# A change to a kernel

A Trainium2 kernel in Tile. Each change is traced through the code before it is run; then its result is given, and at the end why.

## The inputs

From the reference program:

~~~python
D_MODEL = 1024
BATCH = 1
SEQ = 256
DEPTH = 2
GRID_W = 64
CTX_LEN = 256
HEAD_DIM = 64
A_Q_HEADS = 6
A_KV_HEADS = 2
B_HEADS = 6
C_GROUPS = 4
C_WIDTH = C_GROUPS * HEAD_DIM
A_Q_W = A_Q_HEADS * HEAD_DIM
A_KV_W = A_KV_HEADS * HEAD_DIM
B_W = B_HEADS * HEAD_DIM
Q_W = A_Q_W + B_W
KV_W = 2 * A_KV_W + 2 * B_W
MIX_W = A_Q_W + B_W + C_WIDTH
PROJ_W = Q_W + KV_W + 3 * C_WIDTH
PROJ_SPLIT = (A_Q_W, Q_W, Q_W + KV_W, Q_W + KV_W + C_WIDTH, Q_W + KV_W + 2 * C_WIDTH)
KV_SPLIT = (A_KV_W, 2 * A_KV_W, 2 * A_KV_W + B_W)
Q_BLOCK = 128
WIN_R = 8
WIN_C = 16
ROPE_FREQS = HEAD_DIM // 4
ROPE_THETA = 10000.0
CONV_W = 3
FFN_DIM = 2816
N_MOD = 9
EPS = 1e-6
SSD_D_INNER = D_MODEL
SSD_HEADDIM = 64
SSD_HEADS = SSD_D_INNER // SSD_HEADDIM
SSD_GROUPS = 2
SSD_STATE = 128
SSD_CONV = 5
SSD_CHUNK = 128
MLSTM_D = D_MODEL
MLSTM_HEADS = 8
MLSTM_HEADDIM = MLSTM_D // MLSTM_HEADS
MLSTM_CHUNK = 128
GLA_HEADS = 4
GLA_DK = D_MODEL // 2
GLA_DV = D_MODEL
GLA_RANK = 16
GLA_TAU = 16.0
def setup_inputs(seed=0):
    out = dict(first_inputs(seed))
    for name, value in second_inputs(seed + 1).items():
        if name != "x":
            out[name + "_2"] = value
    return out
def setup_inputs(seed=0):
    import zlib
    import numpy as np
    out = dict(_drawn_inputs(seed))
    spreads = {}
    factors = {'qk_g': 7.938, 'rpb': 8.0, 'ab_ig_bias_2': 8.0}
    for name, (base, spread) in spreads.items():
        noise = np.random.default_rng([zlib.crc32(name.encode()), seed]).standard_normal(out[name].shape)
        drawn = base * np.exp(spread * noise) if base else spread * noise
        out[name] = jnp.asarray(drawn.astype(out[name].dtype))
    for name, factor in factors.items():
        out[name] = (out[name] * factor).astype(out[name].dtype)
    return out
~~~

## The kernel

This version passes the check below. Parts that the changes do not touch are left out, as marked.

~~~python
from contextlib import nullcontext
from itertools import chain, islice
import concourse.bass as bass
from concourse import mybir
F32 = mybir.dt.float32
F32R = mybir.dt.float32r
ALU = mybir.AluOpType
ACTF = mybir.ActivationFunctionType
AXX = mybir.AxisListType.X
NFF = 22
NEG = -1.0e30
VEC = {}
# ... lines 13 to 45 left out
TPB = 8
# ... lines 47 to 52 left out
class Weights:
    def __init__(self, B, src, nblocks):
        self.B, self.src, self.nb = B, src, nblocks
        self.dma_at = 0
        self.split_at = 0
        self.parts = {}
        self.raws = {}
        self.pos = 0
        self.aside = 0
        self.held = False
        self.alone = False
        self.place = {}
        self.share = 0
    def _dma(self):
        nc = self.B.nc
        if self.dma_at < self.nb:
            with self.B.tc.high_priority() if self.dma_at >= self.B.EARLY else nullcontext():
                r = self.B.wraw.tile([128, TPB * 128], F32, tag="raw", name="raw")
# ... lines 71 to 73 left out
    def _split(self, urgent=True):
        nc = self.B.nc
        b = self.split_at
        if b < self.nb:
# ... lines 78 to 80 left out
            with self.B.tc.high_priority() if urgent and b >= self.B.EARLY else nullcontext():
                aside = self.aside > 0
                eng = nc.gpsimd if aside or self.share and b % self.share == 0 else nc.vector
                self.aside = max(0, self.aside - 1)
                pool, w, tags, kw = self.place.pop(b, (self.B.wsp, TPB * 128, ("whi", "wlo"), {}))
                self.parts[b] = []
                for o in range(0, TPB * 128, w):
                    if len(tags) == 1:
                        x = pool.tile([128, 2 * w], F32R, tag=tags[0], name="w", **kw)
                        hi, lo = x[:, 0:w], x[:, w:2 * w]
                    else:
                        hi, lo = [pool.tile([128, w], F32R, tag=x, name="w", **kw) for x in tags]
                    ri = r[:, o:o + w]
                    if aside and self.alone:
                        nc.gpsimd.tensor_tensor(out=hi, in0=ri, in1=self.B.zero.to_broadcast([128, w]), op=ALU.add)
                    else:
                        nc.scalar.activation(out=hi, in_=ri, func=ACTF.Copy)
                    eng.tensor_tensor(out=lo, in0=ri, in1=hi.bitcast(F32), op=ALU.subtract)
                    self.parts[b] += [(hi, lo, j) for j in range(w // 128)]
            self.split_at += 1
            self._dma()
    def go_on(self, aside):
        if self.held:
            self.held = False
            self.aside = aside
            while self.split_at <= min((self.pos - 1) // TPB + self.B.LOOK, self.nb - 1):
                self._split(False)
    def take(self, n=1):
        b, i = divmod(self.pos, TPB)
        assert i + n <= TPB
        if i == 0:
            while self.split_at <= min(b if self.held else b + self.B.LOOK, self.nb - 1):
                self._split()
            self.parts.pop(b - 1, None)
        self.pos += n
        hi, lo, j = self.parts[b][i]
        return hi[:, j * 128:(j + n) * 128], lo[:, j * 128:(j + n) * 128]
    def to(self, b):
# ... lines 119 to 125 stand in the diff
    FILL = [2] * 12 + [1] * 12
    CUT = (1, 3, 5)
    MMB = 5
    SMB = 3
    def __init__(self, tc, A, nblocks):
        self.tc, self.nc, self.A = tc, tc.nc, A
        self.nblocks = nblocks
        self.evn = 0
        self.later = None
        self.last = False
        self.rn = {}
    def v(self, name, i=0, n=1):
        o = VEC[name][0] + i
        return self.vec[:, o:o + n]
    def mm3(self, ps, w, x, first, last):
        mm = self.nc.tensor.matmul
        mm(ps, w[0], x[0], start=first, stop=False)
        mm(ps, w[0], x[1], start=False, stop=False)
        mm(ps, w[1], x[0], start=False, stop=last)
    def mm3t(self, ps, x, w, first, last):
        mm = self.nc.tensor.matmul
        mm(ps, x[0], w[0], start=first, stop=False)
        mm(ps, x[0], w[1], start=False, stop=False)
        mm(ps, x[1], w[0], start=False, stop=last)
    def psum(self, name="mm"):
        return self.ps.tile([128, 512], F32, tag="mm", name=name)
    def psmall(self, name="sm"):
        return self.ps.tile([128, 512], F32, tag="sm", bufs=self.SMB, name=name)
    def act(self, out, in_, func=ACTF.Copy, **kw):
        self.nc.scalar.activation(out=out, in_=in_, func=func, **kw)
# ... lines 156 to 161 left out
    def ts(self, out, a, s1, s2, op0, op1=None):
        if op1 is None:
# ... lines 164 to 168 left out
    def parts(self, pool, w, tag, name, bufs=None):
        kw = {} if bufs is None else {"bufs": bufs}
        return (pool.tile([128, w], F32R, tag=tag, name=name + "h", **kw),
                pool.tile([128, w], F32R, tag=tag, name=name + "l", **kw))
    def split(self, pool, src, w, tag, name, bufs=None, hi="act", lo="dve"):
# ... lines 174 to 189 left out
    def rstd(self, src, n, shape, bias=None):
        t = self.sml.tile(shape, F32, tag="rs%d" % shape[1], bufs=4, name="rs")
        self.act(t, src, ACTF.Sqrt, scale=1.0 / n, bias=self.eps[:shape[0], :] if bias is None else bias)
# ... lines 193 to 218 left out
    def normed(self, pool, t):
        if t == 3:
            g = self.tmp.tile([128, 2, 512], F32, tag="G", bufs=1, name="hn")
            return g[:, 0], g[:, 1]
        p, tag, bufs = (self.tmp, "y2", 2) if t == 2 else (self.tmp, "t", 2) if pool is not self.p1 else (pool, "hn", 4)
        return [p.tile([128, 512], F32, tag=tag, bufs=bufs, name="hn") for _ in range(2)]
    def wide(self, pool, name):
        if self.wp is not None:
            pool, tag, bufs = self.wp
            return pool.tile([128, 512], F32, tag=tag, bufs=bufs, name=name)
        return pool.tile([128, 512], F32, tag="ck", name=name)
    by_act = False
    wp = None
    up = None
    def ht(self, t):
        return self.hl[:, t, :] if t < 2 else self.hc[:, t - 2, :]
    def pre(self, pool, T, A, shift, by=None, need=None, urgent=0):
        nc = self.nc
        nt = T // 128
        by = nt if by is None else by
        us = {}
        for t0 in range(0, nt, by):
            ts = range(t0, t0 + by)
            hn = {}
            for t in ts:
                h = self.ht(t)
                r = self.rn.pop(t) if t in self.rn else self.rms_rows(h)
                hn[t] = self.normed(pool, t - t0)
                with self.tc.high_priority():
                    for i in range(2):
# ... lines 249 to 255 stand in the diff
                    us[c] = self.parts(pool, T, "ck", "u")
                with self.tc.high_priority() if t0 < urgent else nullcontext():
                    p = self.psmall("tr")
                    x = None if shift is None else self.tmp.tile([128, 512], F32, tag="t", bufs=2, name="ux")
                    for t in ts:
                        nc.tensor.transpose(p[:, t * 128:(t + 1) * 128],
                                            hn[t][c // 4][:, (c % 4) * 128:(c % 4 + 1) * 128], self.ident)
                    for t in range(t0, t0 + by, 2):
                        o = slice(t * 128, min(t + 2, t0 + by) * 128)
                        if shift is None:
                            self.scaled(us[c], p, A(c, t // 2), o)
                        else:
                            self.act(x[:, o], p[:, o], ACTF.Identity, scale=A(c, t // 2), bias=shift(c, t // 2))
                    o = slice(t0 * 128, (t0 + by) * 128)
                    if shift is not None:
                        self.cp(us[c][0][:, o], x[:, o])
                        self.tt(us[c][1][:, o], x[:, o], us[c][0][:, o].bitcast(F32), ALU.subtract)
                yield us[c], o
    def pre1(self, pool, l, k, T, by=None, need=None):
        if self.later is not None:
            us, self.later = chain(self.begun, self.later), None
            return us
        return self.pre(pool, T, lambda c, s: self.Am[l][:, k, c, s:s + 1],
                        lambda c, s: self.mod[l][:, k * 24 + c, s:s + 1], by, need, 0 if k == 1 else 2)
    def follow(self, nxt):
        if nxt is not None:
            self.later = self.pre1(self.p1, *nxt, 512, 2)
    def pre2(self, l, k):
        return self.pre(self.up, 256, lambda c, s: self.v("ng2", (l * 4 + k) * 8 + c), None, 1, urgent=2)
    def gain_rows(self, rows):
        g = self.tmp.tile([128, 2, 512], F32, tag="G", bufs=1, name="G")
# ... lines 287 to 294 left out
    def gain2(self, l, k):
        return lambda c, s: self.v("ng2", (l * 4 + k) * 8 + c)
    def out_tile(self, pool, p, g, t, i, yg, ss):
        y = self.wide(pool, "yg") if i == 0 else self.tmp.tile([128, 512], F32, tag="y2", bufs=2, name="y2")
        x = self.new_ss()
        self.act(y, p, ACTF.Square, accum_out=x)
        if i == 0:
            ss[t] = self.half_bias(x)
        else:
            ss[t] = x, ss[t]
        self.tt(y, p, g, ALU.mult)
        yg[t, i] = y
    def out_rest(self, yg, ss, t, both):
        r = self.rstd(ss[t][0], 1024.0, [128, 1], bias=ss[t][1])
        h = self.ht(t)
        for i in range(2):
            o = slice(i * 512, (i + 1) * 512)
            self.stt(h[:, o], yg[t, i], r, h[:, o], ALU.mult, ALU.add)
            if self.last:
                (self.nc.sync, self.nc.scalar)[i].dma_start(out=self.A["out"][:, t, o], in_=h[:, o])
        if self.last:
            return
        self.rn[t] = self.rms_rows(h, both)
    def out_half(self, pool, ps, xs, i, G, yg, ss, tail):
        n = len(xs)
        m = tail * i
        for k in range(n - m):
            w = self.W.take(4)
            for t, p in enumerate(ps):
                self.mm3t(p, self.tok(xs[k], t), w, k == 0, k == n - 1)
# ... lines 325 to 333 stand in the diff
                if t == 3 and self.later is not None:
                    self.begun = list(islice(self.later, self.AHEAD))
                for k in range(m):
                    self.mm3t(p, self.tok(xs[n - m + k], t), ws[k], n - m + k == 0, k == m - 1)
            self.out_tile(pool, p, g[:, t // 2, :], t, i, yg, ss)
            if i == 1:
# ... lines 340 to 351 stand in the diff
                    self.mm3t(po[t, i], self.tok(xs[k], t), w, k == 0, False)
                yield
# ... lines 354 to 369 stand in the diff
            for i in range(2):
                for k in range(4):
                    self.mm3t(po[t, i], self.tok(xs[k], t), ws[k][i], False, k == 3)
                self.out_tile(pool, po[t, i], g[:, i], t, i, yg, ss)
            self.out_rest(yg, ss, t, t == 0)
    def out256(self, pool, xs, G, places):
        po = {}
        for _ in self.out_main(po, xs, len(xs), places):
            pass
        self.out_tail(pool, po, xs[-4:], G)
    def tok(self, x, t):
# ... lines 381 to 388 stand in the diff
        for b in range(end - 4, end):
            self.W.place[b] = self.halves()
        for i in range(2):
            self.out_half(pool, [self.psum("po") for _ in range(4)], xs, i, G, yg, ss, 8)
    def group(self, us, n, T, halves=False):
        ps = [self.psum("gp") if i < self.MMB else self.psmall("gp") for i in range(n)]
        u, ws = [], []
# ... lines 396 to 402 stand in the diff
                u.append(x)
                ws.append([self.W.take() for _ in range(n)])
# ... lines 405 to 416 stand in the diff
        for m, (x, o) in enumerate(us):
            t, c = divmod(m, 8)
            if m == 0:
                self.W.to(b + 4)
            if m == 8:
                self.W.go_on(0)
            if t == 0:
                u.append(x)
                ws.append(self.W.take(4))
            self.mm3t(ps[t], self.tok(x, t), ws[c], c == 0, c == 7)
            if c == 7:
                y = self.tmp.tile([128, 512], F32, tag="y2", bufs=2, name="gy")
                self.evac(y, ps[t])
                for i in range(4):
                    o = (i % 2) * 256 + t * 128
                    self.nc.tensor.transpose(pT[i // 2][:, o:o + 128], y[:, i * 128:(i + 1) * 128], self.ident)
        return [pT[i // 2][:, (i % 2) * 256:(i % 2) * 256 + 256] for i in range(4)], u
    def proj(self, u, T):
        p = self.psum("pj")
        for c in range(8):
            self.mm3(p[:, :T], self.W.take(), (u[c][0][:, :T], u[c][1][:, :T]), c == 0, c == 7)
        return p
    def proj_tm(self, u, nt):
        ps = [self.psum("tm") for _ in range(nt)]
        for c, x in enumerate(u):
            w = self.W.take(4)
            for t in range(nt):
                self.mm3t(ps[t], self.tok(x, t), w, c == 0, c == 7)
        return ps
    def ada_loads(self):
        self.adaw = []
        for c in range(8):
            ws = [self.p1.tile([128, 512], F32, tag="ck", name="adaw") for _ in range(4)]
# ... lines 450 to 478 left out
    def ada_dve(self, m):
# ... lines 480 to 482 left out
        for b in range(2):
            for i in range(2):
                w = self.p1.tile([128, 512], F32, tag="hn", bufs=4, name="adaw")
# ... lines 486 to 490 left out
                        op1=ALU.mult, accum_out=q[:, i, b, s:s + 1])
        self.tt(m, q[:, 0], q[:, 1], ALU.add)
    def ada(self, n):
        nc = self.nc
        for _ in range(n):
            if self.ada_at >= 72:
                return
            l, at = divmod(self.ada_at, 36)
            j = ADA[2 * at]
            dj = ADA[2 * at + 1] - j
            m = self.mod[l][:, j:j + dj + 1:dj, :]
            two = lambda name, i, d: self.v(name, i, d + 1)[:, ::d].unsqueeze(2).to_broadcast([128, 2, 2])
            if self.ada_at < 8:
                with self.tc.high_priority() if self.ada_at not in (1, 2) else nullcontext():
                    self.ada_pe(m)
            else:
                self.ada_dve(m)
            self.ada_at += 1
            self.tt(m, m, two("bada", l * 72 + j, dj), ALU.add)
            i, c = divmod(j, 8)
            kk, r = divmod(i, 3)
            if r == 0:
                self.ts(self.Am[l][:, kk, c, :], m[:, 1, :], 1.0, self.v("ng", (l * 6 + 2 * kk) * 8 + c), ALU.add,
                        ALU.mult)
            else:
                self.stt(self.Gm[l][:, kk, c:c + 2, :], m, 0.5 if kk != 1 else 1.0,
                         two("ng", (l * 6 + 2 * kk + 1) * 8 + c, 1), ALU.mult, ALU.mult)
    def ada_to(self, n):
        self.ada(max(0, n - self.ada_at))
    def ffn1(self, l, j, T, end=0, NG=3, need=None, nxt=None):
# ... lines 521 to 527 stand in the diff
        if self.ada_at == 8:
            self.c_rows()
        start = self.ada_at
        s = []
        for m in range(NFF):
            pg, pu = [ps.pop(0) if ps else self.proj(u, T) for _ in range(2)]
            t = self.tmp.tile([128, 512], F32, tag="t", bufs=2, name="sg")
            self.act(t[:, :T], pg[:, :T], ACTF.Silu)
            self.tt(t[:, :T], t[:, :T], pu[:, :T], ALU.mult)
            s.append(self.split(pool, t[:, :T], T, "ck", "s"))
            self.ada_to(start + -(-(end - start) * (m + 1) // NFF))
        self.preload(ACTF.Sqrt, s[-1][0][:, 0:1].bitcast(F32))
        self.ada_to(end)
        self.follow(nxt)
        if T == 256:
            self.out256(pool, s, self.gain1(l, k), [self.halves() for _ in range(4)])
        else:
            self.out512(pool, s, self.gain1(l, k))
    def acst(self, name):
        o, w = ACST[name]
        return self.ac[:, o:o + w]
    def mcst(self, name):
        o, w = MCST[name]
        return self.mc[:, o:o + w]
    def gcst(self, name):
        o, w = GCST[name]
        return self.gc[:, o:o + w]
    def scores(self, pool, q, kz, t, bias):
        nc = self.nc
        nk, k0 = (512, 0) if t < 2 else (256, 256)
        Ps = []
        sm = self.sml.tile([128, 2], F32, tag="smx", bufs=6, name="smx")
        for a in range(2):
# ... lines 561 to 564 left out
            if bias is not None and t < 2:
# ... lines 566 to 568 left out
            P = pool.tile([128, 512], F32, tag="ck", name="P")
# ... lines 570 to 580 left out
            x = pool.tile([128, 512], F32, tag="ck", name="PT")
# ... lines 582 to 592 left out
    def attn(self, l, last, end, nxt=None):
# ... lines 594 to 596 left out
        pool = self.p1
# ... lines 598 to 601 left out
        kz = [[pool.tile([128, 512], F32R, tag="ck", name="kz") for a in range(3)]
              for i in range(3)]
# ... lines 604 to 612 left out
                y = pool.tile([128, 512], F32R, tag="ck", name="qs")
# ... lines 614 to 618 left out
        gps, u = self.group(self.pre1(pool, l, 1, 512, 2), 3, 512, True)
        for j in range(2):
            keys(kz[1 + j], gps[1 + j])
        vt = []
        for p in self.proj_tm(u, 4):
            t = pool.tile([128, 512], F32, tag="ck", name="vt")
# ... lines 625 to 629 left out
        def half(T):
            p = self.psum("pj")
            for c in range(8):
                self.mm3(p[:, :T], self.W.take(), (u[c][0][:, :T], u[c][1][:, :T]), c == 0, c == 7)
# ... lines 634 to 653 left out
            cx = pool.tile([128, 512], F32, tag="ck", name="cx")
# ... lines 655 to 657 left out
            z = pool.tile([128, 512], F32, tag="ck", name="cz")
# ... lines 659 to 681 left out
        def sums(j):
            T = 512 if j == 0 else Tq
            p = gps[0] if j == 0 else self.proj(u, T)
            x = pool.tile([128, 512], F32, tag="ck", name="qk")
            self.act(x[:, :T], p[:, :T])
            s = self.tmp.tile([128, 512], F32, tag="jk", bufs=1, name="sqh")
            self.act(s[:, :T], p[:, :T], ACTF.Square)
            n = 2 * (T // 128)
            p1 = self.psmall("hs")
            for t in range(T // 128):
                nc.tensor.matmul(p1[:, 2 * t:2 * t + 2], s[:, t * 128:(t + 1) * 128], self.blk,
                                 start=True, stop=True)
            qk.append((x, T, self.rstd(p1[:, :n], 64.0, [128, n])))
        def norm(j):
            x, T, r = qk[j]
            n = T // 128
            p2 = self.psmall("hb")
            rr = self.tmp.tile([128, 512], F32, tag="t", bufs=2, name="rr")
            self.cp(rr[:, :T].rearrange("p (a b) -> p a b", b=64),
# ... lines 701 to 703 left out
            self.stt(x[:, :T], x[:, :T], self.v("qkg", 2 * l + 1) if j == 0 else g8, p2[:, :T], ALU.mult, ALU.mult)
# ... lines 705 to 731 left out
        oh = []
        def finish(step, r):
            j, t, vc, o = step
            yield from self.values(pool, r, vt, vc, o[:, t * 128:(t + 1) * 128])
            if t == nt - 1:
# ... lines 737 to 739 left out
                oh.append(self.split(pool, pf[:, :Tq], Tq, "ck", "o"))
        before = []
        for i in range(6 * nt + self.DEEP):
# ... lines 743 to 745 left out
                    o = pool.tile([128, 512], F32, tag="ck", name="ot")
                if j < 3:
                    q, k, bt, vc = qa[j], kz[0], None, 0
                else:
                    while j - 3 not in heads:
                        fill(1)
                    q, k, bt = heads[j - 3]
                    vc = 128 + 128 * (j - 3)
                sc = self.scores(pool, q, k, t, bt)
                before.append(finish((j, t, vc, o), sc))
                if i == 1 and last:
                    b0 = self.sml.tile([128, 1], F32, tag="b0", name="b0")
                    self.ts(b0, sc[1][:, 0:1], 0.0, None, ALU.mult)
                    self.act(self.av, self.v("alog", 0, 32), ACTF.Exp, bias=b0)
                if t == nt - 1:
                    done.add(j - 3)
                if i == 6 * nt - 1:
                    self.preload(ACTF.Sqrt, sc[1][:, 1:2])
            n = self.FILL[i * 24 // (6 * nt)] * 4 // nt if i < 6 * nt else 0
            fill(n // 2)
            if i % 2 == 0 and self.ada_at < end:
                self.ada(1)
            if i >= self.DEEP:
                f = before.pop(0)
                next(f)
                fill(n - n // 2)
                next(f, None)
            else:
                fill(n - n // 2)
        fill(99)
        oh = oc + oh
        self.ada_to(end)
        self.follow(nxt)
        if last:
            self.out256(pool, oh, self.gain1(l, 1), [self.halves() for _ in range(4)])
        else:
            self.out512(pool, oh, self.gain1(l, 1))
    def ffn2(self, l):
# ... lines 784 to 790 stand in the diff
                for b in range(2):
                    p = ps[2 * m + b] if m < 2 else self.proj(u, 256)
                    c = pool.tile([128, 256], F32, tag="cv", bufs=6, name="cv")
                    ch = b * NFF + m
                    wv = lambda i: self.v("fcw", (l * 3 + i) * 44 + ch)
                    self.act(c, p[:, :256], ACTF.Identity, scale=wv(1), bias=self.v("fcb", l * 44 + ch))
                    self.stt(c[:, 1:], p[:, 0:255], wv(0), c[:, 1:], ALU.mult, ALU.add)
                    self.stt(c[:, 0:255], p[:, 1:256], wv(2), c[:, 0:255], ALU.mult, ALU.add)
                    cs.append(c)
                self.act(cs[0], cs[0], ACTF.Gelu_apprx_tanh)
                self.tt(cs[0], cs[0], cs[1], ALU.mult)
                s.append(self.split(pool, cs[0], 256, "ck", "s"))
            self.preload(ACTF.Sqrt, s[-1][0][:, 0:1].bitcast(F32))
            self.out256(pool, s, self.gain2(l, 3), [wx] * 4)
        self.wp = None
    def to_features(self, tms, gain, c, x, t0=0):
        p = self.psmall("tf")
        o = slice(t0 * 128, (t0 + len(tms)) * 128)
        for t, y in enumerate(tms):
            self.nc.tensor.transpose(p[:, (t0 + t) * 128:(t0 + t + 1) * 128], y, self.ident)
        self.scaled(x, p, self.v(gain, c), o)
    def decay(self, pool, X, Y, mask):
        nc = self.nc
        p = self.psmall("dc")
        for i in range(4):
            nc.tensor.transpose(p[:, i * 128:(i + 1) * 128], X[:, i:i + 1].to_broadcast([128, 128]), self.ident)
        e = pool.tile([128, 4, 128], F32, tag="dec", bufs=6, name="dec")
        for i in range(4):
            self.stt(e[:, i, :], p[:, i * 128:(i + 1) * 128], Y[:, i:i + 1], mask, ALU.add, ALU.min)
        self.act(e, e, ACTF.Exp)
        return e
    def log1p_exp(self, pool, x, shape):
        t = [pool.tile(shape, F32, tag="xe", bufs=3, name="lp") for i in range(3)]
        self.stt(t[0], x, -1.0, x, ALU.mult, ALU.min)
        self.act(t[0], t[0], ACTF.Exp)
        self.ts(t[1], t[0], 1.0, None, ALU.add)
        self.act(t[2], t[1], ACTF.Ln)
        self.stt(t[1], t[1], -1.0, t[0], ALU.add, ALU.subtract)
        self.tt(t[2], t[2], t[1], ALU.subtract)
        return t[2]
    def mixer0(self):
        nc, tc = self.nc, self.tc
        MUL, ADD, SUB, MIN, MAX = ALU.mult, ALU.add, ALU.subtract, ALU.min, ALU.max
        with tc.tile_pool(name="mx0", bufs=1) as sp, tc.tile_pool(name="mck", bufs=16) as ck:
            self.wp = sp, "xe", 3
            self.mc = sp.tile([128, NMCST], F32, name="mc")
# ... lines 837 to 843 stand in the diff
            pd = self.psmall("pd")
            for t in range(2):
                nc.tensor.transpose(pd[:, t * 64:(t + 1) * 64], x[0:64, t * 128:(t + 1) * 128], self.ident[0:64, 0:64])
            G = small([128, 2, 64], "G")
            self.tt(G, pd[:, :128].rearrange("p (t c) -> p t c", t=2),
                    self.v("r64", 0, 64).unsqueeze(1).to_broadcast([128, 2, 64]), ADD)
            X = small([128, 2, 48], "Xg")
            self.cp(X[:, :, 0:32], G[:, :, 0:32])
            self.cp(X[:, :, 32:48], G[:, :, 48:64])
            L = self.log1p_exp(sp, X, [128, 2, 48])
            dt = small([128, 2, 32], "dt")
            self.stt(dt, X[:, :, 0:32], 0.0, L[:, :, 0:32], MAX, ADD)
            ldt = small([128, 2, 2, 16], "ldt")
            self.ts(ldt.rearrange("p a b c -> p (a b c)"), dt.rearrange("p a b -> p (a b)"), 1e-37, None, MAX)
            self.act(ldt, ldt, ACTF.Ln)
            sc = small([128, 2, 2, 24], "sc")
            for t in range(2):
                self.stt(sc[:, t, :, 0:16], dt[:, t, :].rearrange("p (d h) -> p d h", d=2), -1.0,
                         self.av.rearrange("p (d h) -> p d h", d=2), MUL, MUL)
                self.stt(sc[:, t, :, 16:24], X[:, t, 32:48].rearrange("p (d h) -> p d h", d=2), 0.0,
                         L[:, t, 32:48].rearrange("p (d h) -> p d h", d=2), MIN, SUB)
            pc = self.psmall("pc")
            for t in range(2):
                for d in range(2):
                    nc.tensor.matmul(pc[:, (t * 2 + d) * 24:(t * 2 + d + 1) * 24], self.mcst("le" if d == 0 else "ge"),
                                     sc[:, t, d, :], start=True, stop=True)
            cum = small([128, 2, 2, 24], "cum")
            self.cp(cum.rearrange("p a b c -> p (a b c)"), pc[:, :96])
            ncs = small([128, 2, 2, 16], "ncs")
            ecs = small([128, 2, 2, 16], "ecs")
# ... lines 874 to 928 left out
            for j in range(4):
                conv(8 + j, gps[j])
# ... lines 931 to 1148 left out
            wo = self.out_main(po, mix, 16, [place(x) for x in ("y", "og", "vv")] + [(sp, TPB * 128, ("xc",), {})])
# ... lines 1150 to 1178 left out
            pr_o(1)
            for t in range(2):
                qs = ml_scores(0, t)
                more(1)
                for n, _ in enumerate(ml_outs(0, t, qs)):
                    more(n % 2)
            ml_decays(1, ((0, 0), (1, 1)))
            more(2)
            ml_decays(1, ((0, 1), (1, 0)))
            for t in range(2):
                ml_norm(0, t, self.gt)
            for d in range(2):
                for _ in ml_states(1, d):
                    more(1)
            for t in range(2):
                qs = ml_scores(1, t)
                for _ in ml_outs(1, t, qs):
                    more(1 - t)
                ml_norm(1, t, self.tt)
                if t == 0:
                    ml_mix(0, (0, 1))
                    ml_mix(1, (0,))
            more(99)
            self.out_tail(sp, po, mix[12:], self.gain2(0, 1), lambda t: t and ml_mix(1, (1,)))
        self.wp = None
    def mixer1(self):
        nc, tc = self.nc, self.tc
        MUL, ADD, SUB, MIN, MAX = ALU.mult, ALU.add, ALU.subtract, ALU.min, ALU.max
        with tc.tile_pool(name="mx1", bufs=1) as pool, tc.tile_pool(name="gck", bufs=16) as ck:
            self.wp = ck, "wd", 2
# ... lines 1209 to 1215 stand in the diff
            kT = pool.tile([128, 4, 256], F32, name="kT")
            vv = [pool.tile([128, 1024], F32, tag="vv", bufs=2, name="vv") for _ in range(2)]
            sr = [pool.tile([128, 1024], F32, tag="sr", bufs=2, name="sr") for _ in range(2)]
            oo = [pool.tile([128, 1024], F32, tag="oo", bufs=2, name="oo") for _ in range(2)]
            ss = self.sml.tile([128, 8], F32, tag="ssg", name="ss")
            hds = [(h, d) for h in range(4) for d in range(2)]
            bc, qi, kd, eb, att, st = {}, {}, {}, {}, {}, {}
            gx, ge = {}, {}
            ga = pool.tile([128, 8, 256], F32, tag="ge", name="ge")
            for h, d in hds:
                p = self.psmall("lg")
                nc.tensor.matmul(p[:, :256], self.gcst("w2")[32 * d:32 * d + 16, h * 128:(h + 1) * 128],
                                 lr[32 * d:32 * d + 16, :], start=True, stop=True)
                x = gx[h, d] = pool.tile([128, 256], F32, tag="gx", bufs=8, name="gx")
                self.ts(x, p[:, :256], self.v("gb", d * 4 + h), None, ADD)
                e = ge[h, d] = ga[:, 2 * h + d, :]
                self.stt(e, x, -1.0, x, MUL, MIN)
                self.act(e, e, ACTF.Exp)
            def cumulate():
                self.act(ga, ga, ACTF.Ln, bias=1.0)
                for h, d in hds:
                    x, e = gx[h, d], ge[h, d]
                    self.stt(e, x, 0.0, e, MIN, SUB)
                    view = (lambda ap: ap) if d == 0 else (lambda ap: ap[:, ::-1])
                    nc.vector.tensor_tensor_scan(view(x), self.gcst("rs"), view(e), 0.0, MUL, ADD)
                    bc[h, d] = x
            def gates(h, d):
                b = bc[h, d]
                en = 63 if d == 0 else 0
                b3 = b.rearrange("p (c l) -> p c l", l=64)
# ... lines 1246 to 1269 left out
                a = pool.tile([128, 2, 128], F32, tag="at", bufs=8, name="at")
# ... lines 1271 to 1276 left out
            def states(h):
                prev = [None, None]
                for n in range(3):
                    for d in range(2):
# ... lines 1281 to 1286 left out
                        if prev[d] is None:
# ... lines 1288 to 1305 left out
            def pr_qk(h, ps=None):
                for i in range(2):
                    p = ps[i] if ps is not None and ps[i] is not None else self.proj(u, 256)
# ... lines 1309 to 1336 left out
            wo = self.out_main(po, mix, 8, [(pool, TPB * 128, ("ge",), {})] + [place(x) for x in ("vv", "sr", "oo")])
# ... lines 1338 to 1340 left out
            pr_qk(0, gps[1:3])
            cumulate()
            pr_qk(1, (gps[3], None))
# ... lines 1344 to 1357 left out
            states(1)
            for d in range(2):
                g[2, d] = gates(2, d)
            pr_r(0)
            for _ in outs(1):
                pass
            for d in range(2):
                pairs(2, d, *g[2, d])
                g[3, d] = gates(3, d)
            pr_v(1)
            for d in range(2):
                pairs(3, d, *g[3, d])
            norm(0)
            states(2)
            pr_r(1)
            to_mix(0, (0, 1))
            states(3)
            for h in (2, 3):
                for _ in outs(h):
                    more(1)
            norm(1)
            more(99)
            to_mix(1, (0, 1))
            self.out_tail(pool, po, mix[4:], self.gain2(1, 1))
        self.wp = None
    def run(self):
        nc, tc, A = self.nc, self.tc, self.A
        from contextlib import ExitStack
        with ExitStack() as es:
            ent = lambda **k: es.enter_context(tc.tile_pool(**k))
# ... lines 1388 to 1394 stand in the diff
            self.vec = const.tile([128, NVEC], F32, name="vec")
            self.cst = const.tile([128, NCST], F32, name="cst")
            nc.scalar.dma_start(out=self.vec, in_=A["vec"])
            nc.scalar.dma_start(out=self.hl, in_=A["x"][:, 0:2])
            nc.scalar.dma_start(out=self.cst, in_=A["cst"])
            self.ident = self.cst[:, 0:128]
            self.blk = self.cst[:, 128:130]
            self.eps = const.tile([128, 1], F32, name="eps")
            nc.vector.memset(self.eps, 1e-6)
            self.zero = const.tile([128, 1], F32, name="zero")
            nc.vector.memset(self.zero, 0.0)
            self.av = const.tile([128, 32], F32, name="av")
            self.hcw = const.tile([128, 72], F32, name="hcw")
            o = VEC["acw"][0]
            self.ts(self.hcw, self.vec[:, o:o + 72], 0.5, None, ALU.mult)
            self.W = Weights(self, A["w"], self.nblocks)
            self.W.held = True
            with ExitStack() as e1:
                b1 = e1.enter_context(tc.tile_pool(name="b1", bufs=1))
                self.hc = b1.tile([128, 2, 1024], F32, name="hc")
                nc.scalar.dma_start(out=self.hc, in_=A["x"][:, 2:4])
                self.mod = [b1.tile([128, 72, 2], F32, name=f"mod{l}") for l in range(2)]
                self.Am = [b1.tile([128, 3, 8, 2], F32, name=f"Am{l}") for l in range(2)]
                self.Gm = [b1.tile([128, 3, 8, 2], F32, name=f"Gm{l}") for l in range(2)]
                self.cT = b1.tile([128, 8, 32], F32, name="cT")
                nc.vector.memset(self.cT, 0.0)
                cv = self.v("c2", 0, 16).rearrange("p (k s) -> p k s", s=2)
                self.act(self.cT[:, :, 0:2], cv, ACTF.Silu)
# ... lines 1423 to 1433 stand in the diff
                self.attn(1, True, 72)
                self.ffn1(1, 1, 256, 72, 4)
            self.up = ent(name="up", bufs=16)
            self.W.share = 3
            self.by_act = True
            self.mixer0()
            self.W.share = 0
            self.ffn2(0)
            self.mixer1()
            self.last = True
            self.ffn2(1)
def weight_tiles(np, I):
    out = []
    r = np.arange
    def tile(W, k, cols):
        out.append(W[k * 128:(k + 1) * 128, cols])
    def stat(W, cols):
        for k in range(W.shape[0] // 128):
            tile(W, k, cols)
    def group(W, colss):
        for k in range(W.shape[0] // 128):
            for cols in colss:
                tile(W, k, cols)
    def mov(W, cols, ks=None):
        for k in range(W.shape[0] // 128) if ks is None else ks:
            for j in range(len(cols) // 128):
                tile(W, k, cols[j * 128:(j + 1) * 128])
    def halves(W, ks=None):
        mov(W, r(512), ks)
        mov(W, 512 + r(512), ks)
    def ffn(wi, wo, n=4, whole=False):
        F = wi.shape[1] // 2
        cols = [o + m * 128 + r(128) for m in range(F // 128) for o in (0, F)]
        group(wi, cols[:n])
        for c in cols[n:]:
            stat(wi, c)
        if whole:
            mov(wo, r(1024))
        else:
            halves(wo)
    for l in range(2):
        ffn(I["ffn_wi"][l, 0], I["ffn_wo"][l, 0], NG0 if l == 0 else 3)
        W = I["w_in"][l]
# ... lines 1477 to 1481 left out
        for j in (0, 1, None, 2):
            if j is None:
# ... lines 1484 to 1492 left out
        W = I["w_o"][l][rows]
        if l == 0:
            halves(W)
# ... lines 1496 to 1498 left out
    W = I["ab_w_in_2"][0]
# ... lines 1500 to 1513 left out
    W = I["ab_w_out_2"][0]
    mov(W, r(1024))
    ffn(I["ffn_w_up_2"][0], I["ffn_w_down_2"][0], 4, True)
    W = I["c_w_in_2"][0]
    p16 = np.zeros((1024, 16), np.float32)
    W = np.concatenate([W, W[:, 3072:3088], p16, W[:, 3088:3104], p16, pad], 1)
# ... lines 1520 to 1527 left out
    W = I["c_w_out_2"][0]
# ... lines 1529 to 1531 left out
def host_arrays(np, I):
    I = {k: np.asarray(v) for k, v in I.items()}
    f32 = np.float32
    tiles = weight_tiles(np, I)
    nb = -(-len(tiles) // TPB)
    w = np.zeros((nb, 128, TPB, 128), f32)
    for i, t in enumerate(tiles):
        w[i // TPB, :, i % TPB, :] = t
    A = {"w": w.reshape(nb, 128, TPB * 128)}
# ... lines 1541 to 1545 left out
    fm = lambda a: np.asarray(a).reshape(-1, 128).T
# ... lines 1547 to 1549 left out
    V = {
        "ng": fm(I["norm_g"]), "bada": fm(I["b_ada"]), "cw": fm(I["conv_w"]),
        "qkg": np.concatenate([I["qk_g"].reshape(4, 64).T] * 2, 0),
# ... lines 1553 to 1557 left out
        "c2": np.stack([I["c"].reshape(8, 128).T, I["c_ctx"].reshape(8, 128).T], 2).reshape(128, 16),
# ... lines 1559 to 1570 left out
    pos = np.arange(256)
    freq = (f32(1.0) / (f32(10000.0) ** (np.arange(16, dtype=f32) / f32(16)))).astype(f32)
    ang = np.stack([(pos // 64).astype(f32)[:, None] * freq, (pos % 64).astype(f32)[:, None] * freq], 1)
# ... lines 1574 to 1606 left out
    same = (i[:, None] // 64) == (i[None, :] // 64)
# ... lines 1608 to 1628 left out
~~~

## The check

Each version is built for the chip and then run in the instruction-level simulator with its race detector on. The run must end, and the outputs must be finite and agree with the reference within bounds. A version can fail by a data race, a semaphore race, a deadlock, NaN or inf, wrong values, a read of memory that it has not written, or a refusal by the build. The simulator fills memory that was never written with NaN and refuses most reads of bytes that still belong to an earlier tile. Tile gives a tile its slot at its first write; tiles of one tag take their slots in the order in which the code first writes them, while other ready work may be reordered; a deadlock over slots is found when the kernel is built. The race detector takes semaphore waits and drains, with what follows from them, as order. Queue order serves between TensorE's matmuls and transposes, except in the row-tile case below; on another engine it does not order a compute instruction's write after an earlier compute instruction's read, whatever the distance. It also counts as data races, when nothing orders them, two engines on one PSUM bank and 32-partition quadrant, reads included; two matmuls from different row tiles of one tiling mode into one bank and quadrant; and two Pool instructions in which different Q7 cores both read or both write the same 16 partitions, the cores being counted from each operand's start partition. A wait on an engine's compute instruction covers its earlier compute instructions. Most reads of SBUF or PSUM bytes last written under another tensor's name are refused, padding included.

## Change 1, to the kernel above

~~~diff
--- before.py
+++ after.py
@@ -119,7 +119,7 @@
         while self.split_at < min(b, self.nb):
             self._split()
 class Builder:
-    LOOK = 2
+    LOOK = 3
     EARLY = 5
     AHEAD = 4
     DEEP = 2
@@ -249,7 +249,7 @@
                         self.ts(hn[t][i], h[:, i * 512:(i + 1) * 512], r, None, ALU.mult)
             for c in range(8):
                 if c == 2 and T == 512:
-                    self.W.go_on(2)
+                    self.W.go_on(2 if need is not None else 0)
                 if need is not None:
                     need(c)
                 if c not in us:
@@ -325,9 +325,8 @@
         g = self.gain_rows([lambda c, s=s: G(i * 4 + c, s) for s in range(2)])
         if i == 1:
             ws = [self.W.take(4) for _ in range(m - 2)]
-            self.W.to(self.W.pos // TPB + 4)
+            self.W.to(self.W.pos // TPB + 5)
             self.W.held = True
-            self.W.alone = False
             ws += [self.W.take(4) for _ in range(2)]
         for t, p in enumerate(ps):
             if i == 1:
@@ -340,12 +339,15 @@
                 self.out_rest(yg, ss, t, t == len(ps) - 2)
     def out_main(self, po, xs, n, places):
         end = self.W.pos // TPB + n
-        self.W.place.update(zip(range(end - len(places), end), places))
+        m = len(places)
+        self.W.place.update(zip(range(end - m, end), places))
+        if n >= 3 * m + 4:
+            self.W.place.update(zip(range(end - 2 * m - 3, end - m - 3), places))
         for k in range(n - 4):
             for i in range(2):
                 w = self.W.take(4)
                 if i == 0 and not self.W.held:
-                    self.W.to(min(self.W.pos // TPB + self.LOOK + 2, end))
+                    self.W.to(min(self.W.pos // TPB + 6, end + 1))
                 for t in range(2):
                     if (t, i) not in po:
                         po[t, i] = self.psum("po")
@@ -354,16 +356,9 @@
     def out_tail(self, pool, po, xs, G, before=None):
         yg, ss = {}, {}
         g = self.gain_rows([lambda c, i=i: G(i * 4 + c, 0) for i in range(2)])
-        self.W.held = self.W.alone = True
+        self.W.held = True
         ws = [[self.W.take(4) for i in range(2)] for _ in range(4)]
-        b = self.W.pos // TPB + 3
-        self.W.to(b - 1)
-        self.W.aside = 1
-        self.W.to(b)
-        if self.up is not None:
-            self.W.place[b] = self.fourth()
-            self.W.aside = 1
-            self.W.to(b + 1)
+        self.W.to(self.W.pos // TPB + 4)
         for t in range(2):
             if before is not None:
                 before(t)
@@ -381,8 +376,6 @@
         return (x[0][:, t * 128:(t + 1) * 128], x[1][:, t * 128:(t + 1) * 128])
     def halves(self):
         return self.p1, 512, ("ck", "ck"), {}
-    def fourth(self):
-        return self.up, TPB * 128, ("w4", "w4"), {"bufs": 2}
     def out512(self, pool, xs, G):
         yg, ss = {}, {}
         end = self.W.pos // TPB + len(xs)
@@ -396,7 +389,7 @@
         for m, (x, o) in enumerate(us):
             c = m % 8
             if m == 8:
-                self.W.go_on(2)
+                self.W.go_on(0)
             if m < 8:
                 if halves:
                     self.W.held = True
@@ -405,12 +398,9 @@
             for p, w in zip(ps, ws[c]):
                 self.mm3(p[:, o], w, (x[0][:, o], x[1][:, o]), c == 0, c == 7)
         return ps, u
-    def group256(self, us, place):
+    def group256(self, us):
         b = self.W.pos // TPB
-        self.W.held = self.W.alone = True
-        if self.W.split_at <= b + 3:
-            self.W.place[b + 3] = place
-            self.W.aside = 1
+        self.W.held = True
         u, ws = [], []
         ps = [self.psum("gp") for _ in range(2)]
         pT = [self.psum("gT") for _ in range(2)]
@@ -521,7 +511,7 @@
         k = 2 * j
         pool = self.p1
         if T == 256:
-            ps, u = self.group256(self.pre1(pool, l, k, T, 1), self.halves())
+            ps, u = self.group256(self.pre1(pool, l, k, T, 1))
         else:
             us = self.pre1(pool, l, k, T, 2 if NG == 3 else None, need)
             ps, u = self.group(us, NG, T, NG == 3)
@@ -784,7 +774,7 @@
         with self.tc.tile_pool(name=f"f2_{l}", bufs=52) as pool:
             self.wp = pool, "wd", 2
             wx = (pool, TPB * 128, ("wx", "wx"), {"bufs": 8})
-            ps, u = self.group256(self.pre2(l, 2), self.fourth())
+            ps, u = self.group256(self.pre2(l, 2))
             s = []
             for m in range(NFF):
                 cs = []
@@ -837,7 +827,7 @@
             nc.scalar.dma_start(out=self.mc, in_=self.A["mcst"])
             small = lambda shape, name: sp.tile(shape, F32, tag=name, name=name)
             place = lambda tag: (sp, TPB * 128, (tag, tag), {"bufs": 2})
-            gps, u = self.group256(self.pre2(0, 0), self.fourth())
+            gps, u = self.group256(self.pre2(0, 0))
             p = self.proj(u, 256)
             x = self.tmp.tile([128, 512], F32, tag="t", bufs=2, name="gd")
             self.evac(x[0:64, :256], p[0:64, :256])
@@ -1209,7 +1199,7 @@
             self.gc = pool.tile([128, NGCST], F32, name="gc")
             nc.scalar.dma_start(out=self.gc, in_=self.A["gcst"])
             place = lambda tag: (pool, TPB * 128, (tag, tag), {"bufs": 2})
-            gps, u = self.group256(self.pre2(1, 0), self.fourth())
+            gps, u = self.group256(self.pre2(1, 0))
             lr = pool.tile([128, 256], F32, tag="st", bufs=12, name="lr")
             self.evac(lr, gps[0][:, :256])
             qT = pool.tile([128, 4, 256], F32, name="qT")
@@ -1388,7 +1378,7 @@
             const = ent(name="const", bufs=1)
             self.sml = ent(name="sml", bufs=2)
             self.wraw = ent(name="wraw", bufs=3)
-            self.wsp = ent(name="wsp", bufs=3)
+            self.wsp = ent(name="wsp", bufs=4)
             self.tmp = ent(name="tmp", bufs=2)
             self.ps = ent(name="ps", bufs=self.MMB, space=bass.MemoryType.PSUM)
             self.hl = const.tile([128, 2, 1024], F32, name="hl")
@@ -1423,11 +1413,12 @@
                 self.cB = b1.tile([128, 2, 1024], F32, name="cB")
                 self.ac = b1.tile([128, NACST], F32, name="ac")
                 self.ada_at = 0
-                self.p1 = e1.enter_context(tc.tile_pool(name="p1", bufs=54))
+                self.p1 = e1.enter_context(tc.tile_pool(name="p1", bufs=50))
                 self.adp = e1.enter_context(tc.tile_pool(name="adp", bufs=1))
                 self.ada_loads()
                 self.W.aside, self.W.alone = 2, True
                 self.ffn1(0, 0, 512, 32, NG0, lambda c: self.ada_to(c + 1), (0, 1))
+                self.W.alone = False
                 self.attn(0, False, 0, (0, 2))
                 self.ffn1(0, 1, 512, 52, nxt=(1, 0))
                 self.ffn1(1, 0, 512, 72, nxt=(1, 1))
~~~

### Trace

1. The diff in order.
   - `LOOK` goes from 2 to 3, so `take` splits three blocks ahead.
   - `pre` and `group` pass a smaller `aside` to `go_on`, so the low parts go to VectorE instead of Pool.
   - `out_half` splits one block further and no longer clears `alone`.
   - `out_main` places a second set of blocks when `n >= 3 * m + 4`, and looks ahead to `pos // TPB + 6`, capped at `end + 1`.
   - `out_tail` and `group256` lose the `fourth` placement; all four blocks go to `wsp` tags `whi`/`wlo`.
   - `wsp` goes from 3 to 4 bufs. `p1` goes from 54 to 50 bufs, which sets the slots of tag `ck`.
   - `alone` is cleared in `run` after the first `ffn1`.

2. Space. A `wsp` tile is 1024 fp32 = 4096 bytes per partition; two tags with one more slot each add 8192 bytes. Inside `e1`, four fewer `ck` slots of 512 fp32 = 2048 bytes give back 8192 bytes. After `e1`, tag `w4` (2 slots of 4096 bytes) is gone from `up`, again 8192 bytes. Both phases balance.

3. `out_half` with `i == 1`. Six takes of four tiles use three of the last four blocks, so `pos // TPB` is `end - 1`, and once `to(end + 4)` has run, `end` to `end + 3` are split: four blocks for four `wsp` slots. The last four blocks of this output are in `ck` through `place`. The slots being reused held `end - 8` to `end - 5`, whose matmuls stand earlier in the code. This closes.

4. `group256`. The takes are 8 × 4 tiles = 4 blocks, `b` to `b + 3`, exactly four `wsp` slots. At `m == 8`, `go_on(0)` splits up to `(pos - 1) // 8 + 3 = b + 6`. Could those splits, standing before the matmuls of `m = 8..15`, hang? They need slots freed by those matmuls, but the matmuls need only `us`, `ps` and weights already split. Slots are given at first write, so the splits wait while other ready work proceeds.

5. `out_main`. In `ffn2`, `n = 22`, `m = 4`: blocks `end - 11` to `end - 8` take the eight `wx` slots and the last four reuse them after the first set's matmuls. At `k = 0` the look-ahead asks for `b` to `b + 5` in four `wsp` slots; `b + 4` waits for `b`, which needs nothing from `b + 4`. In `mixer0`, `n = 16` meets the condition with equality, so blocks `k = 5..8` go into `y`, `og`, `vv` and `xc`. The code that fills and reads those tags is largely left out, so the question stays open.

6. Pool and `alone`. With `aside = 2` only for the first `go_on`, fewer operations run on Pool. The `zero` operand is memset under its own name before use, and `hi` is SBUF, legal for Pool. This closes.

7. `p1` at 50. In `ffn1` with `T == 512`, `us[c] = self.parts(pool, T, "ck", "u")` takes two tiles for each of 8 values of `c`: 16 slots. Every `proj(u, T)` reads all of them, so none is released before the last projection, `pu` of `m = 21`. Each `s.append(self.split(pool, t[:, :T], T, "ck", "s"))` takes two more, and `s` is read only in `out512`, after the loop. Total wanted: 16 + 2 × 22 = 60, more than 54 as well as 50. How did 54 suffice?

8. The count at 54. 54 - 16 = 38 slots hold `s[0]` to `s[18]`. The split of `m = 19` waits, keeping its `t` tile; `m = 20` fills the second of tag `t` (`bufs=2`). Both have finished with their PSUM tiles, since the Silu and the multiply write into `t`. For `m = 21`, `pg` and `pu` take two of the five `mm` banks (`MMB = 5`). Their matmuls end, `u` is released, and `s[19]` proceeds. The passing constant is explained.

9. The same count at 50. 50 - 16 = 34 slots hold `s[0]` to `s[16]`.
   - `m = 17`: no `ck` slot, so its `t` tile stays live.
   - `m = 18`: its `t` tile fills the second slot.
   - `m = 19`: no `t` slot, so Silu cannot write; `pg` and `pu` hold two `mm` banks.
   - `m = 20`: two more banks, four in all.
   - `m = 21`: `pg` takes the fifth bank; `pu` needs a sixth.

   The matmuls of `pu` at `m = 21` cannot start, so all 16 `u` tiles remain, so `s[17]` gets no slot, so `t` of `m = 17` is not released.

10. Can anything break that ring? `proj` calls only `self.psum`, tag `mm`, not `psmall`, so the three `sm` banks do not help. `ps.pop(0)` supplies only the first projections. Other live `ck` tiles, such as `adaw`, would only take slots. `u` cannot be freed in part: `mm3` reads `x[0]` and `x[1]` for every `c`, and the `pu` accumulation never begins. The split's body is left out, but `out_half` reads its result through `tok` as `x[0]` and `x[1]`, two 512-wide operands per entry; `parts` gives the same pair. A reorder cannot help either, since tiles of one tag are first written in code order.

11. Weighing. The `mixer0` placement in step 5 is only possible trouble and comes late. The ring of `ck`, `t` and `mm` in steps 9 and 10 arises in the first `ffn1` on every schedule, one bank short. The forecast is a slot deadlock, found while the kernel is built.

Verdict before the run: it deadlocks (chance of passing: 10 in 100).

### Result

The version deadlocked.

~~~text
DeadlockException: Deadlock detected!
Tile sh_2285 (needed by I-2287, InstActivation from kernel.py::155) is waiting for a slot of tag 'ck' of pool 'p1' (bufs=50); all of that tag's slots are held by sh_1093, sh_1190, sh_1287, sh_1384, sh_1481, sh_1578, sh_1675, sh_1800, sh_1897, sh_1994, sh_2091, sh_2188, sh_673, sh_736, sh_802, sh_899, sh_996, sl_1094, sl_1191, sl_1288, sl_1385, sl_1482, sl_1579, sl_1676, sl_1801, sl_1898, sl_1995, sl_2092, sl_2189, sl_674, sl_737, sl_803, sl_900, sl_997, uh_263, uh_313, uh_381, uh_425, uh_475, uh_525, uh_569, uh_619, ul_264, ul_314, ul_382, ul_426, ul_476, ul_526, ul_570, ul_620.
Tile sg_2476 (needed by I-2477, InstActivation from kernel.py::155) is waiting for a slot of tag 't' of pool 'tmp' (bufs=2); all of that tag's slots are held by sg_2282, sg_2379.
Tile pj_2639 (needed by I-2646, InstMatmult from kernel.py::142) is waiting for a slot of tag 'mm' of pool 'ps' (bufs=5); all of that tag's slots are held by pj_2414, pj_2445, pj_2511, pj_2542, pj_2608.
Tile w_2711 (needed by I-2713, InstActivation from kernel.py::97) is waiting for a slot of tag 'whi' of pool 'wsp' (bufs=4); all of that tag's slots are held by w_2512, w_2543, w_2609, w_2640.
Tile G_3304 (needed by I-3310, InstActivation from kernel.py::155) is waiting for a slot of tag 'G' (without tag= or offset=, a tile's tag is its name) of pool 'tmp' (bufs=1); all of that tag's slots are held by G_3041.
Tile raw_2613 (needed by I-2614, InstDMACopy from kernel.py::71) is waiting for a slot of tag 'raw' (without tag= or offset=, a tile's tag is its name) of pool 'wraw' (bufs=3); all of that tag's slots are held by raw_2450, raw_2516, raw_2547.
If the tiles on a line above must be live at the same time, raise bufs= for their tag or give some of them another tag.
  line 1615, in kernel: with tile.TileContext(nc) as tc:
~~~

## Trying a fix

Steps 9 and 10 found this ring. The 50 holders of 'ck' are 16 u tiles and 34 for s[0] to s[16]; sg_2476 is m = 19, and pj_2639 is pu of m = 21, missing one 'mm' bank. A repair must supply that bank; tag "sm" has three without new SBUF space.

~~~diff
--- before.py
+++ after.py
@@ -422,6 +422,6 @@
                     self.nc.tensor.transpose(pT[i // 2][:, o:o + 128], y[:, i * 128:(i + 1) * 128], self.ident)
         return [pT[i // 2][:, (i % 2) * 256:(i % 2) * 256 + 256] for i in range(4)], u
-    def proj(self, u, T):
-        p = self.psum("pj")
+    def proj(self, u, T, small=False):
+        p = self.psmall("pj") if small else self.psum("pj")
         for c in range(8):
             self.mm3(p[:, :T], self.W.take(), (u[c][0][:, :T], u[c][1][:, :T]), c == 0, c == 7)
@@ -521,5 +521,5 @@
         s = []
         for m in range(NFF):
-            pg, pu = [ps.pop(0) if ps else self.proj(u, T) for _ in range(2)]
+            pg, pu = [ps.pop(0) if ps else self.proj(u, T, m == NFF - 1) for _ in range(2)]
             t = self.tmp.tile([128, 512], F32, tag="t", bufs=2, name="sg")
             self.act(t[:, :T], pg[:, :T], ACTF.Silu)
~~~

With m = 19 and m = 20 in four 'mm' banks and both projections of m = 21 in 'sm', the last reads of u can run, so s[17] gets its slots; T = 256 gains the same. SBUF stays balanced. The risks lie behind this fault: attn now has 50 'ck' slots with many of its lines left out, and mixer0 places blocks in tags whose other uses are not printed. That keeps the forecast near even. Chance of passing: 54 in 100.

The patched version passed the check.

The pass confirms that moving `pg` and `pu` of `m = 21` to `sm` breaks the ring with `p1` at 50, and that this simulated run met no second fault in `attn` or `mixer0`; the patched version was not run on a chip. The patch cures the fault for the check and keeps the change whole. It gives up two `sm` banks for that pair, where moving `pu` alone would have met the count. The try says that a repair must supply the missing bank, which is too strict: by the same count a third slot of tag `t`, or two more slots of `ck`, would also break the ring, at the price of SBUF space.

## Why change 1 failed

What decides is Tile's stated slot rule: a tile takes its slot at its first write, in code order within a tag, and keeps it until its last use. The ring itself follows from the code and the message. Before the change, 54 slots of `ck` left `t` to absorb `m = 19` and `m = 20`, so `m = 21` needed only two `mm` banks.

On a chip. The build stops while the instructions are being ordered, so no program exists and nothing reaches a chip.

The trace in hindsight. The forecast was right. Steps 8 and 9 decided it and hold.

Step 7 is false in "`s` is read only in `out512`": `self.preload(ACTF.Sqrt, s[-1][0][:, 0:1].bitcast(F32))` reads the last entry too, though also after the loop. Step 1 is too broad in saying that `pre` passes a smaller `aside`: it still passes 2 where `need` is given. Step 6 is false in "With `aside = 2` only for the first `go_on`": `run` also sets `self.W.aside` to 2 itself before the first `ffn1`. None of this touches the ring. Step 10's remark that the `sm` banks do not help was true of the code as it stood, and sending the last pair there was the repair.

Step 5 left the `mixer0` tags open on left-out lines, and step 10 relied on the split's unprinted body, which the `sh`/`sl` pairs confirm. The patched version keeps the `mixer0` placement and passed, so that placement was no fault in this check.

To carry over. When a pool's `bufs` is cut, count the tiles live through the longest loop of its shared tag, then follow the overflow through the tags and PSUM banks behind it until the last reader either starts or cannot.
